# A change to a kernel

A Trainium2 kernel in raw Bass. Each change is traced through the code before it is run; then its result is given, and at the end why.

## The inputs

From the reference program:

~~~python
D_MODEL = 1024
BATCH = 1
SEQ = 1024
DEPTH = 2
CHUNK = 64
EPS = 1e-6
NEG = -1e30
TINY = 1e-30
N_BRANCH = 3
BR_WIDTH = D_MODEL // 2
A_HEADS = 4
A_DK = BR_WIDTH // A_HEADS
A_DV = BR_WIDTH // A_HEADS
B_HEADS = 8
B_KV_HEADS = 2
B_HD = BR_WIDTH // B_HEADS
B_GROUP = B_HEADS // B_KV_HEADS
B_ROT = B_HD // 4
ROPE_THETA = 500000.0
WINDOW = 128
WIN_PREV_CHUNKS = WINDOW // CHUNK - 1
C_HEADS = 4
C_DK = BR_WIDTH // C_HEADS
C_DV = BR_WIDTH // C_HEADS
CONV_W = 4
SPLIT_SIZES = (
    A_HEADS * A_DK, A_HEADS * A_DK, A_HEADS * A_DV, BR_WIDTH,
    B_HEADS * B_HD, B_KV_HEADS * B_HD, B_KV_HEADS * B_HD, BR_WIDTH,
    2 * C_HEADS * C_DK, C_HEADS * C_DV, 2 * C_HEADS, C_HEADS * C_DV, BR_WIDTH,
)
N_IN = sum(SPLIT_SIZES)
kernel_name = "hybrid_hgrn2_swa_mlstm_gated"
_drawn_inputs = setup_inputs
def setup_inputs(seed: int = 0) -> dict:
    key = jax.random.key(seed)
    ks = jax.random.split(key, 16)
    f32 = jnp.float32
    nrm = lambda k, shp, sc: jax.random.normal(k, shp, f32) * sc
    f_bias = jnp.broadcast_to(jnp.linspace(3.0, 6.0, C_HEADS, dtype=f32), (DEPTH, C_HEADS))
    mlstm_gate_b = jnp.concatenate([nrm(ks[8], (DEPTH, C_HEADS), 0.1),
                                    f_bias + nrm(ks[9], (DEPTH, C_HEADS), 0.1)], axis=-1)
    return {
        "x": nrm(ks[0], (BATCH, SEQ, D_MODEL), 1.0),
        "norm_g": 1.0 + nrm(ks[1], (DEPTH, D_MODEL), 0.02),
        "w_in": nrm(ks[2], (DEPTH, D_MODEL, N_IN), D_MODEL ** -0.5),
        "conv_w": nrm(ks[3], (DEPTH, CONV_W, 2 * C_HEADS * C_DK), CONV_W ** -0.5),
        "conv_b": nrm(ks[4], (DEPTH, 2 * C_HEADS * C_DK), 0.01),
        "hgrn_lb": nrm(ks[5], (DEPTH, A_HEADS * A_DK), 0.5),
        "hgrn_norm_g": 1.0 + nrm(ks[6], (DEPTH, A_DV), 0.02),
        "attn_sinks": nrm(ks[7], (DEPTH, B_HEADS), 0.5),
        "mlstm_gate_b": mlstm_gate_b,
        "mlstm_norm_g": 1.0 + nrm(ks[10], (DEPTH, C_HEADS * C_DV), 0.02),
        "w_mg": nrm(ks[11], (DEPTH, D_MODEL, N_BRANCH * D_MODEL), D_MODEL ** -0.5),
        "b_mg": nrm(ks[12], (DEPTH, N_BRANCH * D_MODEL), 0.01),
        "w_br": nrm(ks[13], (DEPTH, N_BRANCH, BR_WIDTH, D_MODEL), BR_WIDTH ** -0.5),
        "w_out": nrm(ks[14], (DEPTH, D_MODEL, D_MODEL), D_MODEL ** -0.5),
        "final_g": 1.0 + nrm(ks[15], (D_MODEL,), 0.02),
    }
def setup_inputs(seed=0):
    import zlib
    import numpy as np
    out = dict(_drawn_inputs(seed))
    spreads = {}
    factors = {'norm_g': 3.284,
     'conv_b': 32.382,
     'hgrn_lb': 3.288,
     'hgrn_norm_g': 6.184,
     'attn_sinks': 64.0,
     'mlstm_norm_g': 8.0,
     'b_mg': 8.0,
     'final_g': 8.196}
    for name, (base, spread) in spreads.items():
        noise = np.random.default_rng([zlib.crc32(name.encode()), seed]).standard_normal(out[name].shape)
        drawn = base * np.exp(spread * noise) if base else spread * noise
        out[name] = __import__('jax').numpy.asarray(drawn.astype(out[name].dtype))
    for name, factor in factors.items():
        out[name] = (out[name] * factor).astype(out[name].dtype)
    return out
~~~

## The kernel

This version passes the check below. Parts that the changes do not touch are left out, as marked.

~~~python
from contextlib import ExitStack
import numpy as np
import concourse.bass as bass
from concourse import mybir
F32 = mybir.dt.float32
F32R = mybir.dt.float32r
I32 = mybir.dt.int32
ALU = mybir.AluOpType
ACT = mybir.ActivationFunctionType
AX = mybir.AxisListType.X
P = 128
DEPTH = 2
D = 1024
T = 1024
KB = D // P
NT = T // P
HALF = 512
HEADS = 4
BR = 512
CHUNK = 64
EPS = 1e-6
# ... lines 22 to 27 left out
AQ, AF, AI, AZ, BQ, BK, BV, BZ = 0, 512, 1024, 1536, 2048, 2560, 2688, 2816
CQ, CK, CV, CIF, CO, CZ = 3328, 3840, 4352, 4864, 4872, 5384
RING = 3
BEHIND = (2, 2, 3)
C_ID, C_ONE, C_ROT, C_NEG, C_LVL = 0, 128, 256, 384, 512
C_COS = C_LVL + 64 * LEVELS
C_SIN = C_COS + T
C_END = C_SIN + T
R_CW, R_CB, R_LB, R_CG, R_AG, R_NG, R_FG, R_END = 0, 64, 80, 88, 96, 98, 114, 122
# ... lines 37 to 42 left out
        self.sem, self.first, self.per, self.by = sem, first, per, by
        self.layer = sum(per.get(p, 0) * n for p, n in PHASES.items())
    def at(self, here, k):
        phase, layer, index = here
        before = 0
        for p, n in PHASES.items():
            if p == phase:
                break
            before += self.per.get(p, 0) * n
        assert self.first + before + k > 0, "a wait against a register's value stays positive"
        value = layer * (self.layer * self.by) + (self.first + before + k) * self.by
        if self.per.get(phase, 0) and not (isinstance(index, int) and index == 0):
            value = value + index * (self.per[phase] * self.by)
        return self.sem, value
def constants():
# ... lines 58 to 77 left out
    cos, sin = np.ones((P, T), np.float32), np.zeros((P, T), np.float32)
# ... lines 79 to 89 left out
def tiles(ap):
    return ap.rearrange("p (t c) -> p t c", c=P)
def build(nc, x, norm_g, w_in, conv_w, conv_b, hgrn_lb, hgrn_norm_g, attn_sinks, mlstm_gate_b,
          mlstm_norm_g, w_mg, b_mg, w_br, w_out, final_g, consts, dups, out):
    ctx = ExitStack()
    with ctx:
# ... lines 96 to 102 left out
        whi = [place(f"w_hi{s}", D, F32R) for s in range(RING)]
        wlo = [place(f"w_lo{s}", D, F32R) for s in range(RING)]
        hhi = place("h_hi", KB * T, F32R).rearrange("p (k t) -> p k t", k=KB)
        hlo = place("h_lo", KB * T, F32R).rearrange("p (k t) -> p k t", k=KB)
        slots_at = base[0]
        slots = place("slots", 23 * T).rearrange("p (s t) -> p s t", t=T)
        uhi = place("u_hi", 4 * T, F32R, slots_at + 4 * T * 4).rearrange("p (k t) -> p k t", k=4)
        ulo = place("u_lo", 4 * T, F32R, slots_at + 8 * T * 4).rearrange("p (k t) -> p k t", k=4)
        cst = place("constant_table", C_END)
        prm = place("parameter_columns", R_END)
        bmg = place("b_mg_columns", DEPTH * 24)
        hp = place("head_parameters", 16)
        ng = place("norm_g_columns", KB)
        sinks_all = place("sinks_everywhere", 16)
        sinks = place("sink_columns", 8)
# ... lines 118 to 121 left out
        small = place("small", 16 * 5)
        gb = place("gate_bias", 2)
        assert base[0] <= nc.sbuf_usable_end, base[0] - nc.sbuf_usable_end
        ident = cst[:, C_ID:C_ID + P]
        ones = cst[:, C_ONE:C_ONE + P]
        rotm = cst[:, C_ROT:C_ROT + P]
        negm = cst[:, C_NEG:C_NEG + P]
        cos, sin = cst[:, C_COS:C_COS + T], cst[:, C_SIN:C_SIN + T]
        def S(n):
            return slots[:, n, :]
        aq, ak, avt, cq, ck, cvt, bq, z0, z1, z2 = (S(n) for n in range(10))
        ast, cst_v = avt, cvt
        W = [S(10 + n) for n in range(9)]
        kd = [S(19), S(20)]
        vtok, vsh = S(21), S(22)
        xs = slots[:, 0:8, :]
        us = slots[:, 0:4, :]
        mg = slots[:, 12:20, :]
        ga = [S(20), S(21)]
        gt = S(22)
        psum = ctx.enter_context(nc.psum_tensor("psum", [P, 8 * HALF], F32))
        dense = [psum[:, 0:T], psum[:, T:2 * T]]
        mb = [psum[:, 2 * T + n * HALF:2 * T + (n + 1) * HALF] for n in range(4)]
        m01, m23 = psum[:, 2 * T:3 * T], psum[:, 3 * T:4 * T]
# ... lines 146 to 149 left out
        def event(name, first=0, by=1, **per):
            return Event(ctx.enter_context(nc.semaphore(name)), first, per, by)
        landed = [event(f"w_landed{s}", by=16, pro=1, head=(4, 4, 3)[s], merge=1, out=(1, 1, 0)[s]) for s in range(RING)]
# ... lines 153 to 173 stand in the diff
        k_cos = event("k_duplicate_read", pro=4)
        kd_done = event("keys_ready", pro=2)
        v_copied = event("v_copied", pro=1)
        v_t = event("v_transposed", pro=1)
        v_tok = event("v_by_token", pro=1)
        v_sh = event("v_shifted", first=1, by=16, pro=2)
# ... lines 180 to 188 left out
        r_in = event("rows_reloaded", by=16, pro=3)
# ... lines 190 to 273 left out
        br_taken = event("branch_taken", first=1, merge=2)
        m_hi = event("merged_hi", join=KB)
        m_lo = event("merged_lo", join=KB)
        xo_in = [event("x_old_landed0", by=16, out=1), event("x_old_landed1", by=16, out=1)]
        x_dst = event("x_stored", by=16, pro=1)
# ... lines 279 to 286 stand in the diff
            own[name] = event(name + "_step", **per)
# ... lines 288 to 293 stand in the diff
            for ev in events:
                eng.sem_inc(ev.sem, ev.first * ev.by)
        def plain(eng):
            eng.sem_inc(passed, 1)
        def layers(eng, pro, head, mid, branch, merge, join, outs, calm=False):
            with eng.Fori(0, DEPTH, 1) as layer:
                pro(("pro", layer, 0), layer)
                if calm:
                    plain(eng)
                with eng.Fori(0, 2, 1) as g:
                    with eng.Fori(0, 2, 1) as j:
                        i = g * 2 + j
                        head(("head", layer, i), layer, i, g)
                mid(("mid", layer, 0), layer)
                if calm:
                    plain(eng)
                with eng.Fori(0, 3, 1) as b:
                    branch(("branch", layer, b), ("merge", layer, b * 4), b)
                    if calm:
                        plain(eng)
                    with eng.Fori(0, 4, 1) as d:
                        merge(("merge", layer, b * 4 + d), layer, b, d)
                join(("join", layer, 0), layer)
                if calm:
# ... lines 318 to 323 stand in the diff
        def _(sp):
            def load(here, j, src):
                sp.wait_ge(*split.at(here, j - BEHIND[min(j, 2)] + 1))
                s = j % RING
# ... lines 328 to 335 stand in the diff
                    load(here, j, cols(w_in, layer, i * P + c0))
            def merge(here, layer, b, d):
                for j in range(2):
                    load(here, j, cols(w_mg, layer, b * D + d * 256 + j * P))
                src = w_br[bass.ds(layer, 1), bass.ds(b, 1), :, bass.ds(d * 256, 256)]
                load(here, 2, src.rearrange("l b (k p) n -> p (l b k) n", p=P))
            def outs(here, layer, e):
# ... lines 343 to 348 stand in the diff
            step = own["pool"]
            def halve(here, j):
                s = j % RING
                pool.wait_ge(*landed[s].at(here, j // RING + 1))
                pool.wait_ge(*block_done.at(here, j - BEHIND[min(j, 2)] + 1))
                plain(pool)
                pool.tensor_copy(whi[s], raw[s]).then_inc(step.sem, 1)
                pool.wait_ge(*step.at(here, j + 1))
                pool.tensor_tensor(wlo[s], raw[s], whi[s].bitcast(F32), ALU.subtract).then_inc(split.sem, 1)
            def body(n):
                def run(here, *rest):
# ... lines 360 to 366 stand in the diff
                for n in range(n0, n1):
                    ins = pe.transpose(dst[:, (n - n0) * P:(n - n0 + 1) * P], src[:, n * P:(n + 1) * P], ident)
                return ins
            def project(here, j, kk, hi, lo, dst, w0=0, step=P):
                s = j % RING
                for half in range(2):
                    t = slice(half * HALF, (half + 1) * HALF)
                    n = 0
                    for k in range(kk):
                        w = slice(k * step + w0, k * step + w0 + P)
                        for ww, xx in ((whi[s], hi), (wlo[s], hi), (whi[s], lo)):
# ... lines 378 to 427 stand in the diff
            def head(here, layer, i, g):
                def dense_block(j):
                    wait_block(here, j, j % 2, j // 2)
                    project(here, j, KB, hhi, hlo, dense[j % 2]).then_inc(block_done.sem, 1)
# ... lines 432 to 525 left out
                transposes(ck, m01).then_inc(c_kt.sem, 1)
# ... lines 527 to 557 left out
            def merge(here, layer, b, d):
                for j in range(2):
                    wait_block(here, j, j, 0)
                    project(here, j, KB, hhi, hlo, dense[j]).then_inc(block_done.sem, 1)
                pe.wait_ge(*split.at(here, 3))
                pe.wait_ge(*u_lo.at(("branch", layer, b), 4))
# ... lines 564 to 582 stand in the diff
                    ins = pe.transpose(dense[n % 2][:, k * P:(k + 1) * P], xs[:, k, n * P:(n + 1) * P], ident)
                ins.then_inc(fin_t.sem, 1)
        @block.scalar
        def _(act):
            step = own["act"]
            LNEXP = "natural_log_exp_and_others"
# ... lines 589 to 595 stand in the diff
                (rows[R_CG:R_CG + 8, 0:P], mlstm_norm_g.rearrange("l (j c) -> (l j) c", c=P)),
                (rows[R_AG:R_AG + 2, 0:P], hgrn_norm_g),
                (rows[R_NG:R_NG + 16, 0:P], norm_g.rearrange("l (j c) -> (l j) c", c=P)),
                (rows[R_FG:R_FG + 8, 0:P], final_g.rearrange("(j c) -> j c", c=P)),
                (rows[0:DEPTH * 24, P:2 * P], b_mg.rearrange("l (j c) -> (l j) c", c=P)),
                (sinks_all, attn_sinks.rearrange("(o l) h -> o (l h)", o=1).partition_broadcast(P)),
# ... lines 602 to 617 stand in the diff
                    n[0] += 1
                    act.wait_ge(*step.at(here, n[0]))
# ... lines 620 to 629 stand in the diff
                mine()
# ... lines 631 to 651 stand in the diff
                act.activation(W[5][0:4, :], W[4][0:4, :], ACT.Abs).then_inc(step.sem, 1)
                mine()
# ... lines 654 to 659 stand in the diff
                mine()
                act.activation(W[5][0:4, :], W[5][0:4, :], ACT.Exp).then_inc(r_exp.sem, 1)
                act.wait_ge(*r_exp.at(here, 1))
                act.wait_ge(*r_dec.at(here, 1))
# ... lines 664 to 669 stand in the diff
                    act.dma_start(z0[0:32, (kind - 3) * P:(kind - 2) * P],
                                  row_d[kind].rearrange("h (t c) -> (h t) c", c=P)).then_inc(r_in.sem, 16)
                act.dma_start(dec, dec_d.partition_broadcast(P)).then_inc(r_in.sem, 16)
            def head(here, layer, i, g):
# ... lines 674 to 677 left out
                def empty(j, ev, dst, func, **kw):
                    act.wait_ge(*block_done.at(here, j + 1))
                    act.activation(dst, dense[j % 2], func, **kw).then_inc(ev.sem, 1)
                def emptied_by(ev, j):
                    act.wait_ge(*ev.at(here, 1))
                    act.sem_inc(emptied[j % 2].sem, 1)
# ... lines 684 to 691 left out
                for q in range(4):
                    act.wait_ge(*b_d.at(here, q + 1))
                    p = W[q // 2][:, (q % 2) * HALF:(q % 2 + 1) * HALF]
                    act.activation(p, p, ACT.Exp).then_inc(b_e.sem, 1)
                    act.activation(small[:, 32 + 4 * q:36 + 4 * q], small[:, 16 + 4 * q:20 + 4 * q], ACT.Exp).then_inc(step.sem, 1)
# ... lines 697 to 699 left out
                for q in range(4):
                    act.wait_ge(*b_pt.at(here, q + 1))
                    act.activation(W[2 + q // 2][:, (q % 2) * HALF:(q % 2 + 1) * HALF], mb[q], ACT.Copy).then_inc(b_ptc.sem, 1)
# ... lines 703 to 706 left out
                act.dma_start(u_d[1, bass.ds(i, 1)].rearrange("o p t -> p (o t)"), W[8]).then_inc(b_st.sem, 16)
                act.wait_ge(*a_f.at(here, 1))
                act.activation(W[0], W[0], ACT.Ln).then_inc(a_ln.sem, 1)
# ... lines 710 to 753 left out
                act.activation(W[5], m23, ACT.Copy).then_inc(c_vtok.sem, 1)
                act.wait_ge(*c_dx.at(here, 1))
                act.activation(W[0], W[0], ACT.Exp).then_inc(c_dm.sem, 1)
                act.wait_ge(*a_done.at(here, 1))
                act.dma_start(u_d[0, bass.ds(i, 1)].rearrange("o p t -> p (o t)"), W[8]).then_inc(a_stored.sem, 16)
# ... lines 759 to 762 left out
                act.activation(W[3], m01, ACT.Abs).then_inc(c_ab.sem, 1)
                act.wait_ge(*c_mx.at(here, 1))
                act.activation(W[3], W[3], ACT.Ln).then_inc(step.sem, 1)
                mine()
                act.activation(W[3], W[3], ACT.Exp, scale=-1.0).then_inc(c_r.sem, 1)
                act.wait_ge(*c_h.at(here, 1))
                act.activation(W[4], W[8], ACT.Square).then_inc(c_sq.sem, 1)
                act.wait_ge(*c_ss.at(here, 1))
                act.activation(W[3], m01, ACT.Ln, bias=EPS, scale=1.0 / P).then_inc(step.sem, 1)
                mine()
                act.activation(W[3], W[3], ACT.Exp, scale=-0.5).then_inc(c_rs.sem, 1)
                act.wait_ge(*c_done.at(here, 1))
                act.dma_start(u_d[2, bass.ds(i, 1)].rearrange("o p t -> p (o t)"), W[8]).then_inc(c_stored.sem, 16)
                assert n[0] == OWN["act"]["head"], n
            def branch(here, merging, b):
# ... lines 778 to 780 left out
                act.wait_ge(*block_done.at(merging, 0))
                act.wait_ge(*u_lo.at(here, 0))
                act.dma_start(us, u_d[bass.ds(b, 1)].rearrange("b k p t -> p (b k) t")).then_inc(u_in.sem, 16)
                act.wait_ge(*u_in.at(here, 1))
                for k in range(4):
                    act.activation(uhi[:, k, :], us[:, k, :], ACT.Copy).then_inc(u_hi.sem, 1)
            def merge(here, layer, b, d):
                for j in range(2):
                    act.wait_ge(*block_done.at(here, j + 1))
                    act.wait_ge(*br_taken.at(here, 0))
                    act.activation(ga[j], dense[j], ACT.Sigmoid, bias=bmg[:, bass.ds(layer * 24 + b * 8 + d * 2 + j, 1)]).then_inc(g_sig.sem, 1)
# ... lines 792 to 824 stand in the diff
        @block.vector
        def _(dve):
# ... lines 827 to 835 left out
                assert n[0] == OWN["dve"][phase], (phase, n)
            def told(here, ins, ev, k):
# ... lines 838 to 902 stand in the diff
                f, lf, cum, m, a, ig, wend = W[4][0:4, :], W[6][0:4, :], W[1][0:4, :], W[7][0:4, :], W[8][0:4, :], W[3][0:4, :], W[5][0:4, :]
                link(dve.tensor_scalar(lf, f, 0.0, None, ALU.min))
                dve.wait_ge(*r_abs.at(here, 1))
                link(dve.tensor_tensor(lf, lf, wend, ALU.subtract))
# ... lines 907 to 911 left out
                link(dve.tensor_tensor(ig, ig, cum, ALU.subtract))
                link(dve.tensor_tensor(tiles(wend), tiles(ig), tiles(a)[:, :, P - 1:P].to_broadcast([4, NT, P]), ALU.add))
                link(dve.tensor_copy(lf[:, 0:P], a[:, 0:P]))
                told(here, dve.tensor_tensor(tiles(lf)[:, 1:NT, :], tiles(a)[:, 1:NT, :],
# ... lines 916 to 928 stand in the diff
                for w in range(4):
                    plain(dve)
                    link(dve.tensor_copy(hp[:, 2 * w:2 * w + 2], prm[:, bass.ds(layer * 32 + i + w * 8, 5)][:, 0:5:4]))
# ... lines 932 to 942 left out
                dve.wait_ge(*v_sh.at(("head", layer, 0), 0))
# ... lines 944 to 1033 left out
                def taps(j, ev, dst, col, out_ev):
                    dve.wait_ge(*ev.at(here, 1))
                    src = dense[j % 2]
# ... lines 1037 to 1142 left out
            def mid(here, layer):
                dve.wait_ge(*c_stored.at(here, 0))
                dve.memset(slots[:, 12:20, :], 0.0).then_inc(cleared.sem, 1)
                dve.wait_ge(*cleared.at(("branch", layer, 0), 0))
            def branch(here, merging, b):
                for k in range(4):
                    dve.wait_ge(*u_hi.at(here, k + 1))
                    dve.tensor_tensor(ulo[:, k, :], us[:, k, :], uhi[:, k, :].bitcast(F32), ALU.subtract).then_inc(u_lo.sem, 1)
            def merge(here, layer, b, d):
                n, link = counted(here)
                for j in range(2):
# ... lines 1154 to 1156 left out
                    else:
                        dve.wait_ge(*block_done.at(here, 3))
                    link(dve.tensor_tensor(gt, ga[j], (m01, m23)[j], ALU.mult))
                    dst = slots[:, bass.ds(d * 2 + (12 + j), 1), :].rearrange("p o t -> p (o t)")
                    told(here, dve.tensor_tensor(dst, dst, gt, ALU.add), br_taken, j + 1)
                tally("merge", n)
            def join(here, layer):
# ... lines 1164 to 1169 stand in the diff
                    dve.wait_ge(*xo_in[j].at(here, 1))
# ... lines 1171 to 1188 stand in the diff
    import concourse.bacc as bacc
    from concourse.bass_utils import run_bass_kernel_spmd
    nc = bacc.Bacc("TRN2", target_bir_lowering=False, num_devices=1)
# ... lines 1192 to 1197 left out
~~~

## The check

Each version is built for the chip and then run in the instruction-level simulator with its race detector on. The run must end, and the outputs must be finite and agree with the reference within bounds. A version can fail by a data race, a semaphore race, a deadlock, NaN or inf, wrong values, a read of memory that it has not written, or a refusal by the build. The simulator fills memory that was never written with NaN and refuses most reads of bytes that still belong to an earlier tile.

## Change 1, to the kernel above

~~~diff
--- before.py
+++ after.py
@@ -153,21 +153,24 @@
         split = event("w_split", first=2, pro=3, head=11, merge=3, out=2)
         block_done = event("block_done", first=2, pro=3, head=11, merge=3, out=2)
         emptied = [event("dense0_emptied", first=1, pro=2, head=6, merge=1, out=1),
-                   event("dense1_emptied", first=1, pro=1, head=5, merge=1, out=1)]
+                   event("dense1_emptied", first=1, pro=2, head=5, merge=1, out=1)]
+        ident_in = event("identity_landed", by=16)
         setup_in = event("setup_landed", by=16)
+        table_in = event("tables_landed", by=16)
         setup_t = event("setup_transposed")
         setup_c = event("setup_copied")
-        x_in = [event("x_landed0", by=16), event("x_landed1", by=16)]
+        x_in = [event(f"x_landed{n}", by=16) for n in range(4)]
         x_t = event("x_transposed")
         x_c = event("x_copied")
         x_ready = event("x_ready", first=1, out=2)
-        sq = event("squared", pro=8)
-        sq_sum = event("squares_summed", pro=8)
+        sq = event("squared", first=NT, out=2)
+        sum_cleared = event("sum_cleared", join=1)
+        sq_sum = event("squares_summed", first=NT, out=2)
         ssq = event("sum_broadcast", pro=1)
         rstd = event("rstd_ready", pro=1)
         hn = event("h_normalised", pro=8)
         h_hi = event("h_hi_ready", pro=8)
-        h_lo = event("h_lo_ready", pro=8)
+        h_lo = [event("h_lo_even_ready", pro=4), event("h_lo_odd_ready", pro=4)]
         dup_in = event("dups_landed", by=16, pro=1)
         k_copied = event("k_copied", pro=1)
         k_rot = event("k_duplicated", pro=4)
@@ -279,8 +282,8 @@
         fin = event("final_step")
         fin_t = event("final_transposed")
         fin_c = event("final_copied")
-        fin_a = event("final_log")
-        y_out = [event("y_stored0", by=16), event("y_stored1", by=16)]
+        fin_g = event("final_g_landed", by=16)
+        y_out = [event(f"y_stored{n}", by=16) for n in range(4)]
         passed = ctx.enter_context(nc.semaphore("waits_passed"))
         own = {}
         for name, per in OWN.items():
@@ -288,6 +291,8 @@
         block = ctx.enter_context(nc.Block())
         def once(ev, k):
             return ev.sem, (ev.first + k) * ev.by
+        def early(ev, k):
+            return ev.sem, k * ev.by
         def last(ev, k=0):
             return ev.sem, (ev.first + DEPTH * ev.layer + k) * ev.by
         def begin(eng, *events):
@@ -318,6 +323,8 @@
                     plain(eng)
                 with eng.Fori(0, 4, 1) as e:
                     outs(("out", layer, e), layer, e)
+        def wait_lo(eng, here, k):
+            eng.wait_ge(*h_lo[k % 2].at(here, k // 2 + 1))
         def nothing(*_):
             pass
         @block.sync
@@ -328,8 +335,12 @@
                 sp.dma_start(raw[s].rearrange("p (k n) -> p k n", k=src.shape[1]), src).then_inc(landed[s].sem, 16)
             def cols(w, layer, c0, n=P):
                 return w[bass.ds(layer, 1), :, bass.ds(c0, n)].rearrange("l (k p) n -> p (l k) n", p=P)
+            for n in range(NT):
+                if n >= 4:
+                    sp.wait_ge(*once(x_t, n - 3))
+                sp.dma_start(W[1 + n % 4], x[0, n * P:(n + 1) * P, :]).then_inc(x_in[n % 4].sem, 16)
             def pro(here, layer):
-                for j, c0 in enumerate((BK, BV, CIF)):
+                for j, c0 in enumerate((CIF, BK, BV)):
                     load(here, j, cols(w_in, layer, c0))
             def head(here, layer, i, g):
                 for j, c0 in enumerate((BQ, BZ, AQ, AF, AI, CQ, CK, CV, AZ, CO, CZ)):
@@ -343,6 +354,13 @@
                 for j in range(2):
                     load(here, j, cols(w_out, layer, e * 256 + j * P))
             layers(sp, pro, head, nothing, nothing, merge, nothing, outs)
+            sp.wait_ge(*m_lo.at(("join", DEPTH - 1, 0), KB))
+            sp.dma_start(mg[:, 0, :], final_g.rearrange("(o c) -> o c", o=1).partition_broadcast(P)).then_inc(fin_g.sem, 16)
+            for n in range(NT):
+                sp.wait_ge(*once(fin_c, n + 1))
+                sp.dma_start(out[0, n * P:(n + 1) * P, :], W[4 + n % 4]).then_inc(y_out[n % 4].sem, 16)
+            for n in range(4):
+                sp.wait_ge(*once(y_out[n], 2))
         @block.gpsimd
         def _(pool):
             begin(pool, split)
@@ -360,7 +378,15 @@
                     for j in range(n):
                         halve(here, j)
                 return run
-            layers(pool, body(3), body(11), nothing, nothing, body(3), nothing, body(2))
+            def pro(here, layer):
+                halve(here, 0)
+                halve(here, 1)
+                for k in range(1, KB, 2):
+                    pool.wait_ge(*h_hi.at(here, k + 1))
+                    plain(pool)
+                    pool.tensor_tensor(hlo[:, k, :], W[4 + k % 4], hhi[:, k, :].bitcast(F32), ALU.subtract).then_inc(h_lo[1].sem, 1)
+                halve(here, 2)
+            layers(pool, pro, body(11), nothing, nothing, body(3), nothing, body(2))
         @block.tensor
         def _(pe):
             def transposes(src, dst, n0=0, n1=NT):
@@ -378,50 +404,65 @@
                             ins = pe.matmul(dst[:, t], ww[:, w], xx[:, k, t], start=(n == 0), stop=(n == 3 * kk - 1))
                             n += 1
                 return ins
+            def project_landing(j, dst, ready):
+                s = j % RING
+                for k in range(KB):
+                    ready(k)
+                    w = slice(k * P, (k + 1) * P)
+                    for half in range(2):
+                        t = slice(half * HALF, (half + 1) * HALF)
+                        for n, (ww, xx) in enumerate(((whi[s], hhi), (wlo[s], hhi), (whi[s], hlo))):
+                            ins = pe.matmul(dst[:, t], ww[:, w], xx[:, k, t], start=(k == 0 and n == 0), stop=(k == KB - 1 and n == 2))
+                return ins
             def wait_block(here, j, d, k):
                 pe.wait_ge(*split.at(here, j + 1))
                 pe.wait_ge(*emptied[d].at(here, k))
             begin(pe, block_done)
-            pe.wait_ge(*once(setup_in, 12))
-            pe.transpose(m01[:, 0:R_END], W[8][0:R_END, 0:P], ident[0:R_END, 0:R_END])
-            pe.transpose(m01[:, 128:128 + DEPTH * 24], W[8][0:DEPTH * 24, P:2 * P], ident[0:DEPTH * 24, 0:DEPTH * 24]).then_inc(setup_t.sem, 1)
+            pe.wait_ge(*once(ident_in, 1))
             for n in range(NT):
-                pe.wait_ge(*once(x_in[n % 2], n // 2 + 1))
+                pe.wait_ge(*once(x_in[n % 4], n // 4 + 1))
                 if n >= 2:
                     pe.wait_ge(*once(x_c, n - 1))
                 dst = dense[n % 2]
-                src = W[n % 2]
+                src = W[1 + n % 4]
                 for k in range(KB):
                     ins = pe.transpose(dst[:, k * P:(k + 1) * P], src[:, k * P:(k + 1) * P], ident)
                 ins.then_inc(x_t.sem, 1)
+                if n == 3:
+                    pe.wait_ge(*once(setup_in, 11))
+                    pe.transpose(m01[:, 0:R_END], W[8][0:R_END, 0:P], ident[0:R_END, 0:R_END])
+                    pe.transpose(m01[:, 128:128 + DEPTH * 24], W[8][0:DEPTH * 24, P:2 * P], ident[0:DEPTH * 24, 0:DEPTH * 24]).then_inc(setup_t.sem, 1)
             pe.wait_ge(*once(x_c, NT))
+            pe.wait_ge(*once(setup_c, 2))
             def pro(here, layer):
-                pe.wait_ge(*sq_sum.at(here, 8))
+                def duplicate(g, r):
+                    dst = (m01, m23)[r]
+                    for half in range(2):
+                        ins = pe.matmul(dst[:, half * HALF:(half + 1) * HALF], z2[:, (2 * r + g) * P:(2 * r + g + 1) * P],
+                                        W[0][:, half * HALF:(half + 1) * HALF], start=True, stop=True)
+                    ins.then_inc(k_rot.sem, 1)
+                pe.wait_ge(*sq_sum.at(here, 0))
                 for half in range(2):
                     ins = pe.matmul(m01[:, half * HALF:(half + 1) * HALF], ones, W[0][:, half * HALF:(half + 1) * HALF], start=True, stop=True)
                 ins.then_inc(ssq.sem, 1)
-                pe.wait_ge(*h_lo.at(here, 8))
                 wait_block(here, 0, 0, 0)
-                project(here, 0, KB, hhi, hlo, dense[0]).then_inc(block_done.sem, 1)
+                project_landing(0, dense[0], lambda k: wait_lo(pe, here, k)).then_inc(block_done.sem, 1)
                 wait_block(here, 1, 1, 0)
                 project(here, 1, KB, hhi, hlo, dense[1]).then_inc(block_done.sem, 1)
+                wait_block(here, 2, 0, 1)
+                project(here, 2, KB, hhi, hlo, dense[0]).then_inc(block_done.sem, 1)
                 pe.wait_ge(*k_copied.at(here, 1))
                 pe.wait_ge(*dup_in.at(here, 1))
-                for g in range(2):
-                    for r in range(2):
-                        if g:
-                            pe.wait_ge(*k_cos.at(here, r + 1))
-                        dst = (m01, m23)[r]
-                        for half in range(2):
-                            ins = pe.matmul(dst[:, half * HALF:(half + 1) * HALF], z2[:, (2 * r + g) * P:(2 * r + g + 1) * P],
-                                            W[0][:, half * HALF:(half + 1) * HALF], start=True, stop=True)
-                        ins.then_inc(k_rot.sem, 1)
-                wait_block(here, 2, 0, 1)
-                project(here, 2, KB, hhi, hlo, dense[0]).then_inc(block_done.sem, 1)
+                duplicate(0, 0)
+                duplicate(0, 1)
                 pe.wait_ge(*v_copied.at(here, 1))
+                pe.wait_ge(*emptied[1].at(here, 1))
+                transposes(W[2], dense[1]).then_inc(v_t.sem, 1)
+                for r in range(2):
+                    pe.wait_ge(*k_cos.at(here, r + 1))
+                    duplicate(1, r)
+                pe.wait_ge(*r_in.at(here, 3))
                 pe.wait_ge(*k_cos.at(here, 4))
-                transposes(W[2], m01).then_inc(v_t.sem, 1)
-                pe.wait_ge(*r_in.at(here, 3))
                 plain(pe)
                 pe.transpose(mb[2][:, 0:32], z0[0:32, 0:P], ident[0:32, 0:32])
                 pe.transpose(mb[2][:, 32:64], z0[0:32, P:2 * P], ident[0:32, 0:32]).then_inc(r_t.sem, 1)
@@ -564,19 +605,19 @@
                 pe.wait_ge(*br_taken.at(here, 0))
                 project(here, 2, 4, uhi, ulo, m01, 0, 256).then_inc(br_done.sem, 1)
                 project(here, 2, 4, uhi, ulo, m23, P, 256).then_inc(block_done.sem, 1)
-            def join(here, layer):
-                pe.wait_ge(*m_lo.at(here, KB))
             def outs(here, layer, e):
-                for j in range(2):
-                    wait_block(here, j, j, 0)
-                    project(here, j, KB, hhi, hlo, dense[j]).then_inc(block_done.sem, 1)
-            layers(pe, pro, head, nothing, nothing, merge, join, outs, True)
-            pe.wait_ge(*once(fin, 8))
-            for half in range(2):
-                ins = pe.matmul(m01[:, half * HALF:(half + 1) * HALF], ones, W[0][:, half * HALF:(half + 1) * HALF], start=True, stop=True)
-            ins.then_inc(ssq.sem, 1)
-            pe.wait_ge(*once(fin, 16))
+                wait_block(here, 0, 0, 0)
+                project_landing(0, dense[0], lambda k: pe.wait_ge(*m_lo.at(("join", layer, 0), k + 1))).then_inc(block_done.sem, 1)
+                wait_block(here, 1, 1, 0)
+                project(here, 1, KB, hhi, hlo, dense[1]).then_inc(block_done.sem, 1)
+            layers(pe, pro, head, nothing, nothing, merge, nothing, outs, True)
+            pe.wait_ge(*last(x_ready))
             for n in range(NT):
+                if n == 2:
+                    pe.wait_ge(*last(sq_sum))
+                    for t in range(NT):
+                        ins = pe.matmul(m01[:, 2 * t:2 * t + 2], W[0][:, t * P:(t + 1) * P], ones[:, 0:2], start=True, stop=True)
+                    ins.then_inc(ssq.sem, 1)
                 if n >= 2:
                     pe.wait_ge(*once(fin_c, n - 1))
                 for k in range(KB):
@@ -589,7 +630,6 @@
             begin(act, *emptied, b_st, a_stored, c_stored, v_sh)
             rows = W[8]
             loads = [
-                (cst, consts),
                 (rows[R_CW:R_CW + 64, 0:P], conv_w.rearrange("l w (j c) -> (l w j) c", c=P)),
                 (rows[R_CB:R_CB + 16, 0:P], conv_b.rearrange("l (j c) -> (l j) c", c=P)),
                 (rows[R_LB:R_LB + 8, 0:P], hgrn_lb.rearrange("l (j c) -> (l j) c", c=P)),
@@ -602,16 +642,19 @@
                 (gb[0:8, 0:1], mlstm_gate_b[0:1, :].rearrange("l h -> h l")),
                 (gb[0:8, 1:2], mlstm_gate_b[1:2, :].rearrange("l h -> h l")),
             ]
+            act.dma_start(cst[:, 0:2 * P], consts[:, 0:2 * P]).then_inc(ident_in.sem, 16)
             for dst, src in loads:
                 act.dma_start(dst, src).then_inc(setup_in.sem, 16)
+            act.dma_start(cst[:, 2 * P:C_END], consts[:, 2 * P:C_END]).then_inc(table_in.sem, 16)
             act.preload_act_table_set(LNEXP)
-            act.wait_ge(*once(setup_c, 4))
-            act.activation(prm[:, R_LB:R_LB + 8], small[:, 16:24], ACT.Exp).then_inc(setup_c.sem, 1)
             for n in range(NT):
+                act.wait_ge(*once(x_c, n + 1))
                 if n >= 2:
-                    act.wait_ge(*once(x_t, n - 1))
-                act.dma_start(W[n % 2], x[0, n * P:(n + 1) * P, :]).then_inc(x_in[n % 2].sem, 16)
-            act.wait_ge(*once(x_c, NT))
+                    act.wait_ge(*early(sq_sum, n - 1))
+                act.activation(tiles(W[5 + n % 2]), xs[:, :, n * P:(n + 1) * P], ACT.Square).then_inc(sq.sem, 1)
+                if n == 3:
+                    act.wait_ge(*once(setup_c, 4))
+                    act.activation(prm[:, R_LB:R_LB + 8], small[:, 16:24], ACT.Exp).then_inc(setup_c.sem, 1)
             def pro(here, layer):
                 n = [0]
                 def mine():
@@ -620,10 +663,6 @@
                 act.wait_ge(*x_ready.at(here, 0))
                 act.dma_start(x_d.rearrange("k p t -> p k t"), xs).then_inc(x_dst.sem, 16)
                 act.dma_start(z2[:, 0:4 * P], dups).then_inc(dup_in.sem, 16)
-                for k in range(KB):
-                    if k >= 2:
-                        act.wait_ge(*sq_sum.at(here, k - 1))
-                    act.activation(W[1 + k % 2], xs[:, k, :], ACT.Square).then_inc(sq.sem, 1)
                 act.preload_act_table_set(LNEXP)
                 act.wait_ge(*ssq.at(here, 1))
                 act.activation(W[3], m01, ACT.Ln, bias=EPS, scale=1.0 / D).then_inc(step.sem, 1)
@@ -631,21 +670,9 @@
                 act.activation(W[3], W[3], ACT.Exp, scale=-0.5).then_inc(rstd.sem, 1)
                 for k in range(KB):
                     act.wait_ge(*hn.at(here, k + 1))
-                    act.activation(hhi[:, k, :], W[4 + k % 2], ACT.Copy).then_inc(h_hi.sem, 1)
-                act.wait_ge(*h_lo.at(here, 8))
-                act.wait_ge(*block_done.at(here, 1))
-                act.activation(W[0], dense[0], ACT.Copy).then_inc(k_copied.sem, 1)
-                act.wait_ge(*k_copied.at(here, 1))
-                act.sem_inc(emptied[0].sem, 1)
-                act.wait_ge(*block_done.at(here, 2))
-                act.activation(W[2], dense[1], ACT.Copy).then_inc(v_copied.sem, 1)
-                act.wait_ge(*v_copied.at(here, 1))
-                act.sem_inc(emptied[1].sem, 1)
-                act.wait_ge(*v_t.at(here, 1))
-                act.activation(vtok, m01, ACT.Copy).then_inc(v_tok.sem, 1)
-                act.wait_ge(*v_tok.at(here, 1))
-                act.dma_start(vsh[0:64, 0:7 * P], vtok[64:128, 0:7 * P]).then_inc(v_sh.sem, 16)
-                act.dma_start(vsh[64:128, 0:7 * P], vtok[0:64, P:8 * P]).then_inc(v_sh.sem, 16)
+                    act.activation(hhi[:, k, :], W[4 + k % 4], ACT.Copy).then_inc(h_hi.sem, 1)
+                wait_lo(act, here, KB - 2)
+                wait_lo(act, here, KB - 1)
                 act.wait_ge(*if_copied.at(here, 1))
                 act.dma_start(W[4][0:4, :], W[3][4:8, :]).then_inc(f_moved.sem, 16)
                 act.wait_ge(*f_moved.at(here, 1))
@@ -654,6 +681,10 @@
                 act.activation(W[5][0:4, :], W[5][0:4, :], ACT.Exp, scale=-1.0).then_inc(step.sem, 1)
                 mine()
                 act.activation(W[5][0:4, :], W[5][0:4, :], ACT.Ln, bias=1.0).then_inc(r_abs.sem, 1)
+                act.wait_ge(*block_done.at(here, 2))
+                act.activation(W[0], dense[1], ACT.Copy).then_inc(k_copied.sem, 1)
+                act.wait_ge(*k_copied.at(here, 1))
+                act.sem_inc(emptied[1].sem, 1)
                 act.wait_ge(*r_sums.at(here, 1))
                 act.activation(W[6][0:4, :], W[6][0:4, :], ACT.Exp).then_inc(r_inter.sem, 1)
                 act.activation(W[7][0:4, :], W[7][0:4, :], ACT.Exp, scale=-1.0).then_inc(step.sem, 1)
@@ -664,6 +695,16 @@
                 for kind, src in enumerate((W[8], W[6], W[7], W[3], W[5])):
                     act.dma_start(row_d[kind], src[0:4, :]).then_inc(r_out.sem, 16)
                 act.dma_start(dec_d.rearrange("o (h t) -> (o h) t", h=HEADS), small[0:4, 0:NT]).then_inc(r_out.sem, 16)
+                act.wait_ge(*block_done.at(here, 3))
+                act.activation(W[2], dense[0], ACT.Copy).then_inc(v_copied.sem, 1)
+                act.wait_ge(*v_copied.at(here, 1))
+                act.sem_inc(emptied[0].sem, 1)
+                act.wait_ge(*v_t.at(here, 1))
+                act.activation(vtok, dense[1], ACT.Copy).then_inc(v_tok.sem, 1)
+                act.wait_ge(*v_tok.at(here, 1))
+                act.sem_inc(emptied[1].sem, 1)
+                act.dma_start(vsh[0:64, 0:7 * P], vtok[64:128, 0:7 * P]).then_inc(v_sh.sem, 16)
+                act.dma_start(vsh[64:128, 0:7 * P], vtok[0:64, P:8 * P]).then_inc(v_sh.sem, 16)
                 act.wait_ge(*r_out.at(here, 6))
                 act.wait_ge(*x_dst.at(here, 1))
                 for kind in (3, 4):
@@ -792,33 +833,23 @@
                     act.wait_ge(*g_sig.at(here, j + 1))
                     act.sem_inc(emptied[j].sem, 1)
             def join(here, layer):
-                act.wait_ge(*br_taken.at(here, 0))
                 for k in range(KB):
+                    act.wait_ge(*br_taken.at(("merge", layer, 8 + k // 2), k % 2 + 1))
                     act.activation(hhi[:, k, :], mg[:, k, :], ACT.Copy).then_inc(m_hi.sem, 1)
             def outs(here, layer, e):
                 for j in range(2):
                     act.wait_ge(*emptied[j].at(here, 0))
                     act.dma_start(S(8 + j), x_d[bass.ds(e * 2 + j, 1)].rearrange("k p t -> p (k t)")).then_inc(xo_in[j].sem, 16)
+                for j in range(2):
+                    act.wait_ge(*x_ready.at(here, j + 1))
+                    act.wait_ge(*sq_sum.at(here, j - 1))
+                    act.activation(S(20 + j), slots[:, bass.ds(e * 2 + j, 1), :].rearrange("p o t -> p (o t)"), ACT.Square).then_inc(sq.sem, 1)
             layers(act, pro, head, nothing, branch, merge, join, outs)
-            act.wait_ge(*last(x_ready))
-            for k in range(KB):
-                if k >= 2:
-                    act.wait_ge(*once(fin, k - 1))
-                act.activation(W[1 + k % 2], xs[:, k, :], ACT.Square).then_inc(sq.sem, 1)
             act.preload_act_table_set(LNEXP)
             act.wait_ge(*last(ssq, 1))
-            act.activation(W[3], m01, ACT.Ln, bias=EPS, scale=1.0 / D).then_inc(fin_a.sem, 1)
-            act.wait_ge(*once(fin_a, 1))
-            act.activation(W[3], W[3], ACT.Exp, scale=-0.5).then_inc(rstd.sem, 1)
-            for n in range(NT):
-                act.wait_ge(*once(fin_t, n + 1))
-                if n >= 2:
-                    act.wait_ge(*once(y_out[n % 2], n // 2))
-                act.activation(W[5 + n % 2], dense[n % 2], ACT.Copy).then_inc(fin_c.sem, 1)
-                act.wait_ge(*once(fin_c, n + 1))
-                act.dma_start(out[0, n * P:(n + 1) * P, :], W[5 + n % 2]).then_inc(y_out[n % 2].sem, 16)
-            act.wait_ge(*once(y_out[0], 4))
-            act.wait_ge(*once(y_out[1], 4))
+            act.activation(small[:, 0:NT], m01[:, 0:2 * NT].rearrange("p (t o) -> p t o", o=2)[:, :, 0], ACT.Ln, bias=EPS, scale=1.0 / D).then_inc(fin.sem, 1)
+            act.wait_ge(*once(fin, 1))
+            act.activation(small[:, 0:NT], small[:, 0:NT], ACT.Exp, scale=-0.5).then_inc(rstd.sem, 1)
             act.wait_ge(*last(a_stored))
             act.wait_ge(*last(b_st))
             act.wait_ge(*last(c_stored))
@@ -838,65 +869,56 @@
                 ins.then_inc(ev.sem, 1)
                 dve.wait_ge(*ev.at(here, k))
             begin(dve, b_done, a_done, c_done, br_taken, u_lo)
-            dve.wait_ge(*once(setup_t, 1))
-            dve.tensor_copy(prm, m01[:, 0:R_END]).then_inc(setup_c.sem, 1)
-            dve.tensor_copy(bmg, m01[:, 128:128 + DEPTH * 24]).then_inc(setup_c.sem, 1)
-            dve.wait_ge(*once(setup_c, 2))
-            dve.tensor_tensor(small[:, 0:4], prm[:, R_LB:R_LB + 4], prm[:, R_LB + 4:R_LB + 8], ALU.max).then_inc(setup_c.sem, 1)
-            dve.wait_ge(*once(setup_c, 3))
-            lb3 = prm[:, R_LB:R_LB + 8].rearrange("p (l h) -> p l h", l=2)
-            mx3 = small[:, 0:4].unsqueeze(1).to_broadcast([P, 2, 4])
-            dve.tensor_tensor(small[:, 16:24].rearrange("p (l h) -> p l h", l=2), lb3, mx3, ALU.subtract).then_inc(setup_c.sem, 1)
-            dve.wait_ge(*once(setup_c, 5))
-            e0, e1 = prm[:, R_LB:R_LB + 4], prm[:, R_LB + 4:R_LB + 8]
-            k = [5]
-            def then(ins):
-                k[0] += 1
-                ins.then_inc(setup_c.sem, 1)
-                dve.wait_ge(*once(setup_c, k[0]))
-            then(dve.tensor_tensor(small[:, 0:4], e0, e1, ALU.add))
-            then(dve.reciprocal(small[:, 4:8], small[:, 0:4]))
-            then(dve.tensor_tensor(small[:, 8:12], e0, small[:, 4:8], ALU.mult))
-            then(dve.tensor_tensor(small[:, 12:16], e1, small[:, 4:8], ALU.mult))
-            then(dve.tensor_tensor(small[:, 0:4], small[:, 8:12], small[:, 12:16], ALU.add))
-            then(dve.tensor_tensor(e0, small[:, 8:12], small[:, 8:12], ALU.subtract))
-            then(dve.tensor_tensor(e1, small[:, 0:4], small[:, 8:12], ALU.subtract))
-            for h in range(2):
-                r = slice(h * CHUNK, (h + 1) * CHUNK)
-                then(dve.tensor_copy(sinks[r, :], sinks_all[r, :].rearrange("p (c h) -> p c h", h=2)[:, :, h]))
+            def parameters():
+                dve.wait_ge(*once(setup_t, 1))
+                dve.tensor_copy(prm, m01[:, 0:R_END]).then_inc(setup_c.sem, 1)
+                dve.tensor_copy(bmg, m01[:, 128:128 + DEPTH * 24]).then_inc(setup_c.sem, 1)
+                dve.wait_ge(*once(setup_c, 2))
+                dve.tensor_tensor(small[:, 0:4], prm[:, R_LB:R_LB + 4], prm[:, R_LB + 4:R_LB + 8], ALU.max).then_inc(setup_c.sem, 1)
+                dve.wait_ge(*once(setup_c, 3))
+                lb3 = prm[:, R_LB:R_LB + 8].rearrange("p (l h) -> p l h", l=2)
+                mx3 = small[:, 0:4].unsqueeze(1).to_broadcast([P, 2, 4])
+                dve.tensor_tensor(small[:, 16:24].rearrange("p (l h) -> p l h", l=2), lb3, mx3, ALU.subtract).then_inc(setup_c.sem, 1)
+                dve.wait_ge(*once(setup_c, 5))
+                e0, e1 = prm[:, R_LB:R_LB + 4], prm[:, R_LB + 4:R_LB + 8]
+                k = [5]
+                def then(ins):
+                    k[0] += 1
+                    ins.then_inc(setup_c.sem, 1)
+                    dve.wait_ge(*once(setup_c, k[0]))
+                then(dve.tensor_tensor(small[:, 0:4], e0, e1, ALU.add))
+                then(dve.reciprocal(small[:, 4:8], small[:, 0:4]))
+                then(dve.tensor_tensor(small[:, 8:12], e0, small[:, 4:8], ALU.mult))
+                then(dve.tensor_tensor(small[:, 12:16], e1, small[:, 4:8], ALU.mult))
+                then(dve.tensor_tensor(small[:, 0:4], small[:, 8:12], small[:, 12:16], ALU.add))
+                then(dve.tensor_tensor(e0, small[:, 8:12], small[:, 8:12], ALU.subtract))
+                then(dve.tensor_tensor(e1, small[:, 0:4], small[:, 8:12], ALU.subtract))
+                for h in range(2):
+                    r = slice(h * CHUNK, (h + 1) * CHUNK)
+                    then(dve.tensor_copy(sinks[r, :], sinks_all[r, :].rearrange("p (c h) -> p c h", h=2)[:, :, h]))
             for n in range(NT):
                 dve.wait_ge(*once(x_t, n + 1))
                 dve.tensor_copy(xs[:, :, n * P:(n + 1) * P], dense[n % 2].rearrange("p (k c) -> p k c", c=P)).then_inc(x_c.sem, 1)
+                dve.wait_ge(*early(sq, n + 1))
+                dve.tensor_reduce(W[0][:, n * P:(n + 1) * P], W[5 + n % 2].rearrange("p (k c) -> p c k", c=P), AX, ALU.add).then_inc(sq_sum.sem, 1)
+                if n == 3:
+                    parameters()
             dve.wait_ge(*once(x_c, NT))
             dve.sem_inc(x_ready.sem, 1)
+            dve.wait_ge(*once(table_in, 1))
             def pro(here, layer):
                 n, link = counted(here)
                 plain(dve)
                 link(dve.tensor_copy(ng, prm[:, bass.ds(layer * KB + R_NG, KB)]))
-                for k in range(KB):
-                    dve.wait_ge(*sq.at(here, k + 1))
-                    if k == 0:
-                        ins = dve.tensor_copy(W[0], W[1])
-                    else:
-                        ins = dve.tensor_tensor(W[0], W[0], W[1 + k % 2], ALU.add)
-                    told(here, ins, sq_sum, k + 1)
                 dve.wait_ge(*rstd.at(here, 1))
                 for k in range(KB):
-                    if k >= 2:
-                        dve.wait_ge(*h_hi.at(here, k - 1))
-                        dve.wait_ge(*h_lo.at(here, k - 1))
-                    ins = dve.scalar_tensor_tensor(W[4 + k % 2], xs[:, k, :], ng[:, k:k + 1], W[3], ALU.mult, ALU.mult)
+                    if k >= 4:
+                        wait_lo(dve, here, k - 4)
+                    ins = dve.scalar_tensor_tensor(W[4 + k % 4], xs[:, k, :], ng[:, k:k + 1], W[3], ALU.mult, ALU.mult)
                     told(here, ins, hn, k + 1)
-                    if k:
+                    if k % 2:
                         lo(here, k - 1)
-                lo(here, KB - 1)
-                for g in range(2):
-                    dve.wait_ge(*k_rot.at(here, 2 * g + 1))
-                    told(here, dve.tensor_tensor(kd[g], m01, cos, ALU.mult), k_cos, 2 * g + 1)
-                    dve.wait_ge(*k_rot.at(here, 2 * g + 2))
-                    told(here, dve.tensor_tensor(W[1], m23, sin, ALU.mult), k_cos, 2 * g + 2)
-                    told(here, dve.tensor_tensor(kd[g], kd[g], W[1], ALU.add), kd_done, g + 1)
-                dve.wait_ge(*block_done.at(here, 3))
+                dve.wait_ge(*block_done.at(here, 1))
                 told(here, dve.tensor_scalar(W[3][0:8, :], dense[0][0:8, :], gb[0:8, bass.ds(layer, 1)], None, ALU.add), if_copied, 1)
                 dve.sem_inc(emptied[0].sem, 1)
                 dve.wait_ge(*f_moved.at(here, 1))
@@ -916,13 +938,19 @@
                                              tiles(m)[:, 0:NT - 1, P - 1:P].to_broadcast([4, NT - 1, P]), ALU.add), r_sums, 1)
                 dve.wait_ge(*r_inter.at(here, 1))
                 told(here, dve.tensor_copy(small[0:4, 0:NT], tiles(lf)[:, :, P - 1]), r_dec, 1)
+                for g in range(2):
+                    dve.wait_ge(*k_rot.at(here, 2 * g + 1))
+                    told(here, dve.tensor_tensor(kd[g], m01, cos, ALU.mult), k_cos, 2 * g + 1)
+                    dve.wait_ge(*k_rot.at(here, 2 * g + 2))
+                    told(here, dve.tensor_tensor(z1, m23, sin, ALU.mult), k_cos, 2 * g + 2)
+                    told(here, dve.tensor_tensor(kd[g], kd[g], z1, ALU.add), kd_done, g + 1)
                 dve.wait_ge(*r_t.at(here, 1))
                 link(dve.tensor_copy(bcol, mb[2][:, 0:32]))
                 told(here, dve.tensor_copy(wcol, mb[2][:, 32:64]), r_col, 1)
                 tally("pro", n)
             def lo(here, k):
                 dve.wait_ge(*h_hi.at(here, k + 1))
-                dve.tensor_tensor(hlo[:, k, :], W[4 + k % 2], hhi[:, k, :].bitcast(F32), ALU.subtract).then_inc(h_lo.sem, 1)
+                dve.tensor_tensor(hlo[:, k, :], W[4 + k % 4], hhi[:, k, :].bitcast(F32), ALU.subtract).then_inc(h_lo[0].sem, 1)
             def head(here, layer, i, g):
                 n, link = counted(here)
                 dve.wait_ge(*c_done.at(here, 0))
@@ -1164,6 +1192,7 @@
                 for k in range(KB):
                     dve.wait_ge(*m_hi.at(here, k + 1))
                     dve.tensor_tensor(hlo[:, k, :], mg[:, k, :], hhi[:, k, :].bitcast(F32), ALU.subtract).then_inc(m_lo.sem, 1)
+                told(here, dve.memset(W[0], 0.0), sum_cleared, 1)
             def outs(here, layer, e):
                 for j in range(2):
                     dve.wait_ge(*block_done.at(here, j + 1))
@@ -1171,18 +1200,16 @@
                     dst = slots[:, bass.ds(e * 2 + j, 1), :].rearrange("p o t -> p (o t)")
                     told(here, dve.tensor_tensor(dst, dense[j], S(8 + j), ALU.add), x_ready, j + 1)
                     dve.sem_inc(emptied[j].sem, 1)
+                    dve.wait_ge(*sq.at(here, j + 1))
+                    told(here, dve.tensor_tensor(W[0], W[0], S(20 + j), ALU.add), sq_sum, j + 1)
             layers(dve, pro, head, mid, branch, merge, join, outs, True)
-            for k in range(KB):
-                dve.wait_ge(*last(sq, k + 1))
-                if k == 0:
-                    ins = dve.tensor_copy(W[0], W[1])
-                else:
-                    ins = dve.tensor_tensor(W[0], W[0], W[1 + k % 2], ALU.add)
-                ins.then_inc(fin.sem, 1)
-                dve.wait_ge(*once(fin, k + 1))
             dve.wait_ge(*last(rstd, 1))
-            for k in range(KB):
-                dve.scalar_tensor_tensor(xs[:, k, :], xs[:, k, :], prm[:, R_FG + k:R_FG + k + 1], W[3], ALU.mult, ALU.mult).then_inc(fin.sem, 1)
+            dve.wait_ge(*once(fin_g, 1))
+            for n in range(NT):
+                dve.wait_ge(*once(fin_t, n + 1))
+                if n >= 4:
+                    dve.wait_ge(*once(y_out[n % 4], n // 4))
+                dve.scalar_tensor_tensor(W[4 + n % 4], dense[n % 2], small[:, n:n + 1], mg[:, 0, :], ALU.mult, ALU.mult).then_inc(fin_c.sem, 1)
 _INS = ["x", "norm_g", "w_in", "conv_w", "conv_b", "hgrn_lb", "hgrn_norm_g", "attn_sinks", "mlstm_gate_b",
         "mlstm_norm_g", "w_mg", "b_mg", "w_br", "w_out", "final_g"]
 def kernel(**inputs):
~~~

### Trace

1. The hunks, in order.
 - Events: `emptied[1]` pro=2; `x_in` and `y_out` become four; `sq` and `sq_sum` get first=NT, out=2; `h_lo` is split by parity; `ident_in`, `table_in`, `sum_cleared` and `fin_g` are new.
 - Helpers `early` and `wait_lo`.
 - SP loads x into W[1..4], reorders weights to CIF, BK, BV, loads `final_g` into mg[:,0], and stores the output.
 - Pool computes odd `hlo` blocks.
 - PE gets `project_landing`, moved setup transposes, reordered pro, and token-wise final sums in m01.
 - ACT squares during setup and outs, reorders pro, and waits per block in join.
 - DVE moves `parameters()`, the reductions and key rotation (temporary z1 for W[1]), and writes the final output.

2. Setup buffers. x tile n lands in W[1+n%4]. Tile 4 waits `x_t`≥1, so W[1] has been transposed; tile 7 waits 4. PE expects `x_in[n%4]` at 16, then 32, and the second DMA is issued only after the first landed. Squares use W[5], W[6]; n=2 waits `early(sq_sum,1)`, the reader of W[5]; n=7 waits 6, the reader of W[6]. Sums fill W[0] columns 0:128 through 896:1024, so all are written before PE reads them at `sq_sum`≥8.

3. Setup parameters. `loads` held 12 entries, one being `cst`; 11 remain, matching `once(setup_in, 11)`. Identity and ones are columns 0:256, covered by `ident_in`. DVE waits `table_in` before pro, and keys reach PE only after that. Can n=3 deadlock? PE issues setup transposes after x_t 4. DVE needs sq 4, then setup_t. ACT needs x_c 4 and sq_sum 2, then setup_c 4, which DVE supplies before waiting for 5. No cycle. PE waits `setup_c`≥2 before reusing m01.

4. Counts for sums. Layer 0 pro waits sq_sum 8; layer 1 waits 16; `last` gives 24. In outs, j=0 at e=1 waits 8+2-1=9, which is the e=0 read of S(20); j=1 waits 10, the read of S(21). At e=0 layer 0 the values are 7 and 8, already reached. The assertion sees 7 and passes. `x_ready` ends at 17. Is W[0], slot 10, still `ulo` when memset runs? `ulo` occupies slots 8..11. DVE has waited last-merge block_done 3, after PE's final `ulo` product, so it is free.

5. Split low parts. DVE makes k=0,2,4,6 at k=1,3,5,7; Pool makes 1,3,5,7. Writing W[4] for k=4 waits even count 1, W[5] for k=5 waits odd count 1, W[7] for k=7 waits odd count 2. `h_hi` precedes each low subtraction, so ACT's read is covered too. Before gate rows reuse W[4] and W[5], ACT waits both counts at 4. DVE's W[7] write follows `f_moved`, which carries those waits. Pool reads SBUF only, legal by the Trainium skill's PSUM page.

6. `project_landing` interleaves two accumulation groups. The halves occupy separate 2 KiB banks; each starts once at k=0,n=0 and stops at k=7,n=2. The PSUM page says the starting clear covers only the bank written, so neither half loses its sum.

7. Pro order. dense[0] holds CIF; DVE empties it to pro count 1, PE then writes BV there. dense[1] holds BK; ACT copies it to W[0] and increments. V transposes wait for that. ACT copies vtok and increments again, giving two increments for each buffer. Gates need `r_abs`, then ACT's `r_inter`; key rotation starts after `r_dec`, before which it blocks nobody. PE delays duplicate(1,·) for `v_copied`, which ACT reaches after r_exp and r_dec, without needing kd. The `r_in` wait then ends. No cycle. W[2] is overwritten by ACT only after block_done 3; hidden gate lines could name it, but the printed row list does not.

8. z1 as temporary. It is slot 8, outside xs (0..7). The final add reads z1 after k_cos 4 and signals `kd_done`. Could ACT's head write of z1 come first? PE passes k_cos 4 without awaiting `kd_done`, and ACT's pro does not await it. The z1 producer and its waits lie in omitted head lines on ACT and PE, so the order is not shown. The previous passing code must also protect mb[2] until `r_col`, at an unseen wait. Whether that wait precedes the z1 write remains open. No printed line writes z1 in head.

9. Join. ACT waits br_taken at merge index 8+k//2, value k%2+1: k=0 uses merge 8 first update, k=7 merge 11 second. Can early hhi writes damage PE's merge reads? ACT enters join only after its last merge waited block_done 2, covering both projections that read hhi and hlo. The remaining branch products read uhi and ulo. PE then waits each `m_lo` inside `project_landing`, so the removed PE join wait is replaced.

10. Outs resources. S(8+j) is released with emptied. S(20+j), formerly ga, is released since x_ready follows DVE's merges. ACT reads the new xs slot after x_ready. DVE increments emptied before waiting on sq, so PE and ACT both advance.

11. Final. Eight matmuls take W[0] tile [128,128] and ones [128,2] into m01 columns 2t:2t+2, giving token sums on partitions. They follow n=0,1 transposes and precede the n=2 fin_c wait, so rstd does not deadlock. ACT reads even columns into small[:,0:8]. mg[:,0] is W[2]; output uses W[4..7], disjoint. The final_g DMA waits all 16 `m_lo`, after mg reads. At n=4 DVE waits y_out[0] at 16; n=7 waits y_out[3] at 16. SP ends at 32 each. fin_c covers both the output row and dense reuse.

12. The setup, sums, join and final paths close with matching values. The riskiest new access is the z1 read in the key addition against a later head write; its closing line is not printed, though the other riskiest access, hhi in join, closes with `block_done.at(here, j + 1)`. No certain fault follows, so the forecast is a pass with a data race as the main alternative.

Verdict before the run: it passes the check (chance of passing: 63 in 100).

### Result

The version passed the check.

## Why change 1 passed

A near version failed with a data race:

~~~text
PsumBankConflict: PSUM bank conflict (core 0): Activation READ(psum) and the earlier DVE READ(psum) both use PSUM bank 0, partitions 0-31, and nothing orders them: the earlier instruction is DVE instruction #1 and engine Activation is only synchronized with DVE instructions through #0.
Prior Instruction I-3193 : DVE TensorCopy wait:S[x_transposed]>=1 out=[dt.float32@slots_60_set:[[23552, 128], [1024, 8], [1, 128]]] in=[dt.float32@psum_set:[[4096, 128], [1, 1024]]]  update:S[x_copied]++1
[cut]
~~~

From that version to this one:

~~~diff
--- before.py
+++ after.py
@@ -424,5 +424,4 @@
                 if n >= 2:
                     pe.wait_ge(*once(x_c, n - 1))
-                    pe.wait_ge(*early(sq, n - 1))
                 dst = dense[n % 2]
                 src = W[1 + n % 4]
@@ -650,8 +649,8 @@
             act.preload_act_table_set(LNEXP)
             for n in range(NT):
-                act.wait_ge(*once(x_t, n + 1))
+                act.wait_ge(*once(x_c, n + 1))
                 if n >= 2:
                     act.wait_ge(*early(sq_sum, n - 1))
-                act.activation(W[5 + n % 2], dense[n % 2], ACT.Square).then_inc(sq.sem, 1)
+                act.activation(tiles(W[5 + n % 2]), xs[:, :, n * P:(n + 1) * P], ACT.Square).then_inc(sq.sem, 1)
                 if n == 3:
                     act.wait_ge(*once(setup_c, 4))
~~~

The easiest place to break was the setup square. At n=0, DVE's `tensor_copy` reads `dense[0]` once `x_t` reaches 1. In this version ACT waits `act.wait_ge(*once(x_c, n + 1))` and squares `xs[:, :, n * P:(n + 1) * P]` in SBUF. The wait orders it after DVE's write of that slice, and ACT no longer reads the bank in the setup loop.

The near version had ACT wait `once(x_t, n + 1)` and read `dense[n % 2]`. Both readers then started on the same increment, with nothing between them. The message names I-3193, the copy waiting `x_transposed` >= 1, against an Activation read of bank 0. That read is likely the n=0 `Square`, since its instruction is cut off.

The deciding rule is in the message and in the Trainium skill's PSUM page: two engines may not be in one bank and quadrant together, and read against read counts. The page measured ScalarE and VectorE reads colliding on trn2.

PE's extra `early(sq, n - 1)` wait protected ACT's read of `dense` from the next transposes. With that read gone, `once(x_c, n - 1)` covers the only remaining reader.

The trace in hindsight. The forecast was right, but the decisive access was barely examined. Step 2 followed the squares' destinations W[5] and W[6] and the `sq_sum` waits. It never stated their source, `xs`, or that reading `xs` after `once(x_c, n + 1)` keeps ACT off the PSUM bank that DVE reads. Step 3 used x_c 4 only to rule out a deadlock.

The recounted sums hold: `sq_sum` waits of 7 and 8, then 9 and 10, ending at 24; `x_ready` ending at 17.

Step 8 rested on left-out head lines for z1, and step 7 left hidden gate lines open for W[2]. The pass settles both for the simulated order and the checker; no run on the chip is shown.

To carry over. When a change adds a second engine as consumer of a PSUM tile during evacuation, check whether both readers wait on the same producer increment. Reading the SBUF copy after the copy's own semaphore removes the bank conflict.
